# A change to a kernel

A Trainium2 kernel in raw Bass. Each change is traced through the code before it is run; then its result is given, and at the end why.

## The inputs

From the reference program:

~~~python
D_MODEL = 1024
BATCH = 1
SEQ = 256
DEPTH = 1
CTX_LEN = 256
GRID_W = 64
D_CONV = 1024
CONV_W = 3
N_Q_HEADS = 8
N_KV_HEADS = 2
HEAD_DIM = 128
GROUP = N_Q_HEADS // N_KV_HEADS
ROPE_THETA = 10000.0
D_FF = 2816
Q_BLOCK = 128
EPS = 1e-6
N_MOD = 9
Q_W = N_Q_HEADS * HEAD_DIM
KV_W = N_KV_HEADS * HEAD_DIM
PIECE_WIDTHS = (D_CONV, D_CONV, D_CONV, Q_W, KV_W, KV_W, 2 * D_MODEL)
D_IN = int(sum(PIECE_WIDTHS))
SPLITS = tuple(int(s) for s in np.cumsum(PIECE_WIDTHS)[:-1])
N_HEADS = 8
HEAD_DIM_2 = 64
N_KV = 2
GROUP_2 = N_HEADS // N_KV
ROT_DIM = HEAD_DIM_2 // 4
ROPE_THETA_2 = 500000.0
CMP_BLOCK = 32
CMP_STRIDE = 16
CMP_HIDDEN = 4 * HEAD_DIM_2
SEL_BLOCK = 64
SEL_TOPK = 16
WINDOW = 512
N_NSA_BRANCHES = 3
ATTN_WIDTH = N_HEADS * HEAD_DIM_2
KV_WIDTH = N_KV * HEAD_DIM_2
POOL_WIDTH = 512
POOL_WINDOWS = (2, 4, 8, 16)
POOL_GROUP = POOL_WIDTH // len(POOL_WINDOWS)
D_FF_2 = 4 * D_MODEL
IN_WIDTH = sum(IN_SIZES)
NEG_INF = -1e30
FORCE_SCORE = 1e4
def setup_inputs(seed=0):
    out = dict(first_inputs(seed))
    for name, value in second_inputs(seed + 1).items():
        if name != "x":
            out[name + "_2"] = value
    return out
def setup_inputs(seed=0):
    import zlib
    import numpy as np
    out = dict(_drawn_inputs(seed))
    spreads = {}
    factors = {'ctx': 5.715,
     'norm1_g': 3.085,
     'norm3_g': 3.623,
     'q_norm_g': 8.0,
     'k_norm_g': 8.0,
     'cmp_pe_k_2': 64.0,
     'cmp_pe_v_2': 8.0}
    for name, (base, spread) in spreads.items():
        noise = np.random.default_rng([zlib.crc32(name.encode()), seed]).standard_normal(out[name].shape)
        drawn = base * np.exp(spread * noise) if base else spread * noise
        out[name] = __import__('jax').numpy.asarray(drawn.astype(out[name].dtype))
    for name, factor in factors.items():
        out[name] = (out[name] * factor).astype(out[name].dtype)
    return out
~~~

## The kernel

This version passes the check below. Parts that the changes do not touch are left out, as marked.

~~~python
import itertools
from contextlib import ExitStack
import concourse.bass as bass
from concourse import mybir
F32 = mybir.dt.float32
F32R = mybir.dt.float32r
ACT = mybir.ActivationFunctionType
ALU = mybir.AluOpType
AX_X = mybir.AxisListType.X
ds = bass.ds
P = 128
D = 1024
KD = D // P
S = 256
CTX = 256
NB = S + CTX
# ... lines 17 to 22 stand in the diff
GROUP = HQ // HKV
C_BG, C_CG, C_VC = 0, D, 2 * D
C_Q = 3 * D
# ... lines 26 to 28 left out
N_MOD = 9
MOD_TILES = N_MOD * KD
# ... lines 31 to 36 stand in the diff
MOD_BANKS = (0, 1, 2, 0, 1, 2, 0)
MOD_COLS = KD * MOD_ROWS
# ... lines 39 to 53 left out
K_ID, K_EPS, K_R1, K_R2 = 0, P, P + 1, 2 * P + 1
# ... lines 55 to 60 left out
K_END = K_SUM + 32
V_C, V_N1, V_N2, V_N3, V_F1, V_MIX, V_MLP, V_F2 = 0, *(KD * i for i in range(2, 9))
# ... lines 63 to 66 left out
V_BM = V_KG + 1
# ... lines 68 to 81 left out
UNITS = _n
SLOT = KD * 2 * P
HALF = SLOT // 2
LANDED = 16
CMP_PIECES = 8
SWAP_BANKS = (2, 3, 0, 3)
def program(nc, a, out):
    with ExitStack() as ctx:
        def sb(name, shape, dt=F32):
            return ctx.enter_context(nc.sbuf_tensor(name, shape, dt))
        def sem(name):
            return ctx.enter_context(nc.semaphore(name))
        raw = sb("raw", [P, 2, SLOT])
# ... lines 95 to 98 left out
        x_hi = sb("x_hi", [P, KD, NB], F32R)
        x_lo = sb("x_lo", [P, KD, NB], F32R)
        h_hi = sb("h_hi", [P, KD, NB], F32R)
        h_lo = sb("h_lo", [P, KD, NB], F32R)
        sq = sb("sq", [P, KD, NB])
        s1 = sb("s1", [P, 2, NB])
        t1 = sb("t1", [P, 2, NB])
        scr = sb("scr", [P, 4 * D])
        cst = sb("cst", [P, K_END])
        ones = sb("ones", [P, P])
# ... lines 109 to 114 stand in the diff
        turned = sb("turned", [P, MOD_COLS])
        mods = sb("mods", [P, MOD_TILES, 2])
        am = sb("am", [P, 3, KD, 2])
        gate_half = sb("gate_half", [P, 2, KD, 2])
        var = sb("var", [P, 2 * TT])
        one_of_group = sb("one_of_group", [P, 2])
# ... lines 121 to 142 left out
        ps_u = ctx.enter_context(nc.psum_tensor("ps_u", [P, 4, 512], F32))
        ps_a = ctx.enter_context(nc.psum_tensor("ps_a", [P, 4, 512], F32))
        sq_flat = sq[:].rearrange("p k n -> p (k n)")
        bm = vec[:, V_BM:V_BM + MOD_TILES]
# ... lines 147 to 151 left out
        mod_slots = (wide_scr[:, 0, :], wide_scr[:, 1, :], scr[:, 0:SLOT], scr[:, SLOT:2 * SLOT])
# ... lines 153 to 171 left out
        cmp_v = s1[:, 0, :].rearrange("p (l g c) -> p l g c", l=CS, g=G2)
        cmp_in = (cmp_k, cmp_v)
        g_feat = s1[0:3 * H2, 1, 0:S]
        hid_parts = q_cur
# ... lines 176 to 181 stand in the diff
        q2 = x[:, 0:4, S:NB]
        r_mix = u_pad[:, 0:S]
# ... lines 184 to 190 left out
        ident = cst[:, K_ID:K_ID + P]
# ... lines 192 to 197 left out
        def vcol(v, m):
            return vec[:, v + m:v + m + 1] if isinstance(m, int) else vec[:, ds(m + v, 1)]
        def segs(n):
            return [(0, slice(0, S))] if n == S else [(0, slice(0, S)), (1, slice(S, NB))]
        vec_landed = sem("vectors_landed")
        x_landed = [sem("tokens_landed0"), sem("tokens_landed1")]
        ident_landed = sem("identity_landed")
        cst_landed = sem("constants_landed")
        late = sem("late_landed")
        raw_landed = [sem("raw_landed0"), sem("raw_landed1")]
        mod_landed = [sem(f"mod_landed{i}") for i in range(4)]
# ... lines 209 to 212 left out
        drained = sem("unit_drained")
        mod_done = sem("mod_unit_done")
        mod_added = sem("mod_products_added")
        mod_summed = sem("mod_chunk_summed")
        mod_turned = sem("mod_turned")
        ones_ready = sem("ones_ready")
        vec_ready = sem("vec_ready")
        pad_ready = sem("silu_pad_ready")
        sq_ready = sem("squares_ready")
        sq_sums = sem("squares_summed")
# ... lines 223 to 226 left out
        first_added = sem("first_tile_of_pair_added")
        rb_done = sem("rstd_spread")
# ... lines 229 to 234 stand in the diff
        shift_ready = sem("shift_columns_ready")
        shift_rows = sem("shift_times_weights_done")
        shift_copied = sem("shift_rows_copied")
# ... lines 238 to 241 left out
        mods_ready = sem("mods_ready")
        scale_ready = sem("scale_ready")
# ... lines 244 to 337 left out
        def _(sp):
            def load(pr, k, kcs):
                sp.wait_ge(l_ready, 4 * pr + (2 * k + 2))
                cols = slice(0, kcs * 2 * P)
                sp.dma_start(raw[:, k % 2, cols], a["stream"][2 * pr + k, :, cols]).then_inc(raw_landed[k % 2], LANDED)
            def units(first, count, kcs=KD):
                with sp.Fori(0, count // 2) as p:
                    for j in range(2):
                        load(p, first + j, kcs)
                if count % 2:
                    load(0, first + count - 1, kcs)
            def run(first, end):
# ... lines 350 to 368 stand in the diff
            sp.wait_ge(shift_rows, 1)
            for n in range(MOD_RIDE):
                load(0, 2 + n, KD)
# ... lines 372 to 375 left out
            def late_cmp_weights():
                for c in range(2):
                    sp.dma_start(cmp_w[1][:, c, :], a["cmp_w"][2 + c]).then_inc(cmp_landed[1], 16)
            run(FIRST["ffn2"], FIRST["ffn2"] + 4)
            sp.wait_ge(drained, FIRST["wout"] + 2)
            for piece in range(CMP_PIECES):
                load(0, FIRST["ffn2"] + 4 + piece, KD)
                cols = slice(piece * 2 * SLOT // CMP_PIECES % SLOT, piece * 2 * SLOT // CMP_PIECES % SLOT + 2 * SLOT // CMP_PIECES)
                c = piece * 2 // CMP_PIECES
                sp.dma_start(cmp_w[0][:, c, cols], a["cmp_w"][c, :, cols]).then_inc(cmp_landed[0], 16)
# ... lines 386 to 388 left out
            sp.wait_ge(stat_done, 4)
            late_cmp_weights()
            run(FIRST["kcvc"] + 4, UNITS)
            for i in range(4):
                chunks = slice(2 * i, 2 * i + 2)
                sp.wait_ge(x_normed, 2 * i + 2)
                sp.dma_start(out[:, chunks, :], x[:, chunks, 0:S]).then_inc(stored, 16)
            sp.wait_ge(stored, 16 * 4)
# ... lines 397 to 407 stand in the diff
            for g in range(HKV):
                with pool.Fori(0, 2) as p:
                    for j in range(2):
                        k = FIRST["conv"] + 4 * g + j
                        if j == 0:
                            pool.wait_ge(drained, FIRST["gates"] + 2 + GROUP * (g + 1))
# ... lines 414 to 416 left out
            def pool_group(i):
# ... lines 418 to 424 left out
                width, step = 1, 0
                bufs = (s1[:, 0, :], s1[:, 1, :])
                while width < w:
                    dst, lo = bufs[step % 2], 2 * width - 1
# ... lines 429 to 435 left out
                cnt = cst[:, K_CNT + i * PAD:K_CNT + (i + 1) * PAD]
                pool.tensor_tensor(res[:, 0:PAD], sums_w[:, PAD:2 * PAD], cnt, ALU.mult)
                pool.tensor_scalar(res[:, PAD:S], sums_w[:, 2 * PAD:PAD + S], 1.0 / w, None, ALU.mult)\
# ... lines 439 to 445 stand in the diff
            pool.memset(kc_st.bitcast(F32), 0.0).then_inc(k2_zeroed, 1)
            for r in range(4):
# ... lines 448 to 452 left out
                pool_group(r)
            sums(4, S)
# ... lines 455 to 464 stand in the diff
                act.activation(w_hi[:, k % 2, cols], raw[:, k % 2, cols], ACT.Copy).then_inc(h_ready, 1)
            def splits(pr, k):
                split(pr, k, 0)
                split(pr, k, 1)
            def done(pr, k):
                act.wait_ge(halves_done, 4 * pr + (2 * k + 6))
            def bank(k, t, n=S):
                return ps_u[:, 2 * (k % 2) + t, 0:n]
            act.wait_ge(vec_landed, 16)
            act.wait_ge(pad_ready, 1)
            for i in range(2):
                act.activation(sc_pad[:, :, i], vec[:, V_C + i * KD:V_C + (i + 1) * KD], ACT.Silu).then_inc(pad_ready, 1)
            def token_squares(half):
                for kc in range(4 * half, 4 * half + 4):
                    act.wait_ge(x_landed[half], 16)
                    act.activation(sq[:, kc, :], x[:, kc, :], ACT.Square).then_inc(sq_ready, 1)
            def prepare_root():
                act.activation(table[:], eps, ACT.Sqrt)
            def roots(n, tiles, width=D):
                act.wait_ge(stat_done, n + 1)
                act.activation(root[:, 0:tiles], ps_a[:, 3, 0:tiles], ACT.Sqrt, bias=eps, scale=1.0 / width)\
                   .then_inc(root_done, 1)
            def norm_hi(i, n, shift):
# ... lines 488 to 493 stand in the diff
                                             bias=mods[:, shift * KD + kc, s:s + 1])
                    ins.then_inc(xh_ready, 1)
            def squares(pr, k, m, n, early=None):
                for t in range(2):
                    if t == 0 and early is not None:
                        act.wait_ge(first_added, early)
                    else:
                        act.wait_ge(drained, 2 * pr + (k + 3))
                    act.activation(sq[:, m + t, 0:n], x[:, m + t, 0:n], ACT.Square).then_inc(sq_ready, 1)
            def out_parts(k, m, dst, gain, early):
                split(0, k + 2, 1)
                for t in range(2):
# ... lines 506 to 509 left out
                    act.activation(dst[:, m + t, :], x[:, m + t, 0:S], ACT.Identity, scale=gain(m + t)).then_inc(xh_ready, 1)
                if m < KD - 2:
                    split(0, k + 3, 0)
                for t in range(2):
                    act.activation(sq[:, m + t, 0:S], x[:, m + t, 0:S], ACT.Square).then_inc(sq_ready, 1)
            def out_step(pr, k0, i, n, early, last=True, more=True):
# ... lines 516 to 519 left out
                if last and i == 3:
                    squares(pr, k0 + 2, 4, n)
                    if more:
                        split(pr, k0 + 5, 0)
# ... lines 524 to 540 stand in the diff
                b = 2 * (k % 2)
                act.activation(s1[:, j, :].rearrange("p (t n) -> p t n", t=2), ps_u[:, b:b + 2, S:NB], ACT.Copy).then_inc(lo_copied, 1)
            def split_ahead(pr, k):
                split(pr, k + 3, 0)
            def swiglu(base, count, n):
                def slab(pr, k, c, chunks, last, lead=0):
                    def inner(p, j, biased=False):
                        split(pr + p, k + j + 2, 0)
# ... lines 549 to 557 stand in the diff
                        act.wait_ge(prod_done, c + 2 * p + (j + 1))
                        act.activation(h_hi[:, 2 * p + j, 0:n], t1[:, j, 0:n], ACT.Copy).then_inc(hh_done, 1)
                        split(pr + p, k + j + 2, 1)
                    if lead:
                        inner(0, 0, biased=True)
                        inner(0, 1)
                        act.dma_start(cst[:, K_R1:K_END], a["consts"][:, K_R1:K_END]).then_inc(cst_landed, 16)
# ... lines 565 to 845 left out
        def _(dve):
# ... lines 847 to 858 left out
            def split(pr, k, half):
                if half == 0:
                    dve.wait_ge(drained, 2 * pr + k)
                cols = slice(half * HALF, (half + 1) * HALF)
                dve.wait_ge(h_ready, 4 * pr + (2 * k + half + 1))
                dve.tensor_tensor(w_lo[:, k % 2, cols], raw[:, k % 2, cols], w_hi[:, k % 2, cols].bitcast(F32),
                                  ALU.subtract).then_inc(l_ready, 1)
            def splits(pr, k):
                split(pr, k, 0)
                split(pr, k, 1)
            def done(pr, k):
                dve.wait_ge(halves_done, 4 * pr + (2 * k + 6))
            def bank(k, t, n=S):
# ... lines 872 to 881 stand in the diff
                for kc in range(2):
                    for v in range(2):
# ... lines 884 to 887 left out
                        else:
                            dve.wait_ge(mod_added, 4 * n + 2 * kc + v - 1)
# ... lines 890 to 899 stand in the diff
                dve.tensor_tensor(mods[:, cols, :], turned_cols, bm[:, cols].unsqueeze(2).broadcast_to([P, KD, 2]), ALU.add)\
                   .then_inc(mods_ready, 1)
                dve.wait_ge(mods_ready, c + 1)
            def scale_of(i, chunk, v):
                dve.scalar_tensor_tensor(am[:, i, :, :], mods[:, chunk * KD:(chunk + 1) * KD, :], 1.0,
                                         vec[:, v:v + KD].unsqueeze(2).broadcast_to([P, KD, 2]), ALU.add, ALU.mult)\
                   .then_inc(scale_ready, 1)
            def gates_of(i, chunk):
                dve.tensor_scalar(gate_half[:, i, :, :], mods[:, chunk * KD:(chunk + 1) * KD, :], 0.5, None, ALU.mult)\
                   .then_inc(gate_ready, 1)
# ... lines 910 to 916 stand in the diff
                        spread_cols = slice(at + cols.start, at + cols.stop)
# ... lines 918 to 926 stand in the diff
                        hi = x_hi[:, kc, cols].bitcast(F32)
                        dst = x_hi[:, kc, S:NB] if beside else x_lo[:, kc, cols]
                        ins = dve.scalar_tensor_tensor(dst, sq[:, kc, cols],
                                                       mods[:, shift * KD + kc, s:s + 1], hi, ALU.add, ALU.subtract)
                    ins.then_inc(xl_ready, 1)
                z(0)
# ... lines 933 to 951 stand in the diff
                return lambda kc, s: vcol(v, kc)
            def add_out(pr, k, m, n, gate, b=None, first=False):
                done(pr, k)
# ... lines 955 to 964 left out
                ins.then_inc(drained, 1)
# ... lines 966 to 993 left out
            def out_parts(n, k, m, gate, dst, hi, gain):
# ... lines 995 to 997 left out
                for t in range(2):
                    dve.wait_ge(xh_ready, 8 * n + m + t + 1)
                    dve.scalar_tensor_tensor(dst[:, m + t, :], x[:, m + t, 0:S], gain(m + t),
                                             hi[:, m + t, :].bitcast(F32), ALU.mult, ALU.subtract).then_inc(xl_ready, 1)
                if m < KD - 2:
# ... lines 1003 to 1024 stand in the diff
                def gate(m, s):
                    return gate_half[:, i, m, s:s + 1]
                def pair(pr, k, c, m, j, biased=False):
                    split(pr, k + 2, 0)
                    if biased:
                        dve.wait_ge(shift_summed, 1)
                        dve.tensor_copy(first_bias, ps_a[:, 3, S:S + 4]).then_inc(bias_ready, 1)
                    dve.wait_ge(silu_done, c + 1)
# ... lines 1033 to 1045 stand in the diff
                    split(pr, k + 2, 0)
                    dve.wait_ge(silu_done, c + 1)
                    dve.tensor_tensor(t1[:, j, 0:S], s1[:, j, 0:S], s1[:, j, S:NB], ALU.mult).then_inc(prod_done, 1)
                    dve.wait_ge(hh_done, c + 1)
                    dve.tensor_tensor(h_hi[:, m, S:NB], t1[:, j, 0:S], h_hi[:, m, 0:S].bitcast(F32), ALU.subtract).then_inc(drained, 1)
# ... lines 1051 to 1058 left out
                if n == NB:
                    at = 0
                    for chunks in SLABS:
                        for u in range(chunks + 4):
                            if u < chunks:
                                pair(0, base + at + u, count + u, u, u % 2, biased=at + u == 0)
                            else:
                                if u == chunks and at == 0:
                                    dve.wait_ge(gate_ready, 1)
                                out_step(0, base + at + chunks, u - chunks, n, gate, chunks == SLABS[2])
                            if at + u < MOD_SUMMED:
# ... lines 1070 to 1076 stand in the diff
                                    scale_of(1, 4, V_N2)
                                if c == 5:
                                    scale_of(2, 7, V_N3)
# ... lines 1080 to 1088 left out
                else:
# ... lines 1090 to 1093 left out
                    split(0, base + 24 + SLABS[2] + 2, 0)
                    for o in range(4):
# ... lines 1096 to 1105 stand in the diff
            for t in range(HKV):
                dve.wait_ge(k_squared, t + 1)
                ins = dve.tensor_scalar(k_all[:, t, :], bank(k, t, NB), vcol(V_KG, 0), None, ALU.mult)
                ins.then_inc(drained if t else k_gained, 1)
# ... lines 1110 to 1113 left out
            dve.tensor_copy(v_feat[:, 1, :], bank(k + 1, 1, NB)).then_inc(drained, 1)
# ... lines 1115 to 1376 left out
            def scaled(h, r, g):
                dve.wait_ge(exp_done, 2 * HQ + h + 1)
                dve.tensor_tensor(sc_c[:], sc_c[:], cmul, ALU.mult).then_inc(cmp_steps, 1)
                dve.wait_ge(cmp_steps, 2 * h + 1)
                dve.tensor_reduce(total2[:, :, 0], sc_c[:], AX_X, ALU.add).then_inc(cmp_steps, 1)
                dve.wait_ge(cmp_steps, 2 * h + 2)
                dve.tensor_scalar(total2[:], total2[:], 1e-30, None, ALU.max).then_inc(coef_steps, 1)
                dve.wait_ge(coef_steps, 3 * h + 1)
                dve.reciprocal(inv2[:], total2[:]).then_inc(coef_steps, 1)
                dve.wait_ge(coef_steps, 3 * h + 2)
                dve.tensor_tensor(inv2[:], inv2[:], g_head[:, :, :, r + 4 * g], ALU.mult).then_inc(coef_steps, 1)
                dve.wait_ge(coef_steps, 3 * h + 3)
                for qt, rows in ((0, probs_lo), (1, probs_hi)):
                    for b in range(2):
                        dve.tensor_scalar(rows[:, b, :], rows[:, b, :], inv2[:, qt, b + 1:b + 2], None, ALU.mult)
                for qt in range(TT):
                    ins = dve.tensor_scalar(pc[:, qt, 0:NC], sc_c[:, qt, :], inv2[:, qt, 0:1], None, ALU.mult)
                ins.then_inc(p_ready, 1)
# ... lines 1395 to 1454 left out
            def relu2(pr, k, c, summed, last, made):
                for u in range(4):
# ... lines 1457 to 1467 left out
                    else:
# ... lines 1469 to 1471 left out
                        for t in range(2):
# ... lines 1473 to 1475 left out
                            ins.then_inc(drained if t else last_lo, 1)
# ... lines 1477 to 1483 left out
            dve.wait_ge(rb_done, 6)
# ... lines 1485 to 1487 left out
        @block.tensor
        def _(pe):
# ... lines 1490 to 1499 stand in the diff
                        ins = pe.matmul(ps_a[:, 3, t:t + 1], sq[:, kc, t * P:(t + 1) * P], ones[:, 0:1],
                                        start=(kc == first and t == 0), stop=(kc == last and t == tiles - 1))
                if kc == last:
                    ins.then_inc(stat_done, 1)
# ... lines 1504 to 1509 left out
            def spread(n, tiles):
                pe.wait_ge(recip_done, n + 1)
                for t in range(tiles):
                    ins = pe.matmul(ps_a[:, 2, t * P:(t + 1) * P], rstd[:, t:t + 1].broadcast_to([P, P]), ident, start=True, stop=True)
                ins.then_inc(rb_done, 1)
# ... lines 1515 to 1517 left out
            def mod(u, b, quarter, slot, landed, free):
                pe.wait_ge(mod_landed[slot], landed)
                if quarter == 0 and free:
                    pe.wait_ge(mod_turned, free)
                for kc in range(2):
                    for g in range(P // MOD_ROWS):
                        rows = slice(g * MOD_ROWS, (g + 1) * MOD_ROWS)
                        lo = (kc * (P // MOD_ROWS) + g) * MOD_COLS
                        ins = pe.matmul(ps_a[rows, b, 0:MOD_COLS], sc_pad[:, 2 * quarter + kc, :], mod_slots[slot][:, lo:lo + MOD_COLS],
                                        start=(quarter == 0 and kc == 0), stop=(quarter == MOD_QUARTERS - 1 and kc == 1))
# ... lines 1528 to 1534 stand in the diff
                        ins = pe.matmul(ps_a[rows, MOD_BANKS[c], 0:MOD_COLS], one_col[:, v, :],
                                        mod_sums[:, c % 2, v, g * MOD_COLS:(g + 1) * MOD_COLS], start=(v == 0), stop=(v == 1))
                ins.then_inc(mod_summed, 1)
            def unit(pr, k, operand, n=S, kcs=KD, ready=None, b=None, lag=2, parts=1, wide=False):
                pe.wait_ge(drained, 2 * pr + (k + 3 - lag))
                b = k % 2 if b is None else b
                span = kcs // parts
                for i in range(kcs):
# ... lines 1543 to 1547 left out
                    for t in range(2):
                        dst = ps_u[:, 2 * b + t, part * n:(part + 1) * n]
                        lo = i * 2 * P + t * P
# ... lines 1551 to 1565 left out
            def beside(rows):
# ... lines 1567 to 1569 left out
            def both_h(kc, t):
                cols = slice(t * S, (t + 1) * S)
# ... lines 1572 to 1576 left out
            def swiglu(base, i, n):
                def slab(s, pr, k, chunks):
# ... lines 1579 to 1581 left out
                    for o in range(4):
# ... lines 1583 to 1585 left out
                        else:
                            unit(pr, k + chunks + o, beside(h_hi), S, chunks, ready=ready, wide=True)
                if n == NB:
                    for k, chunks in ((0, SLABS[0]), (12, SLABS[1]), (24, SLABS[2])):
# ... lines 1590 to 1595 stand in the diff
                                unit(0, base + k + o, from_x(n), n, ready=normed(i))
# ... lines 1597 to 1605 left out
            def keep_busy_front(n):
                for _ in range(n):
# ... lines 1608 to 1633 stand in the diff
                    g = kc % 4
                    ins = pe.matmul(ps_a[32 * g:32 * g + 32, 3, 0:S], shift_pad[:, kc, :], raw[:, k % 2, 2 * P * kc:2 * P * (kc + 1)],
# ... lines 1636 to 1642 stand in the diff
                                        start=True, stop=True)
                    ins.then_inc(shift_summed, 1)
# ... lines 1645 to 1651 stand in the diff
            keep_busy(2)
            spread(1, 4)
            keep_busy(4)
            k = FIRST["k"]
# ... lines 1656 to 1662 stand in the diff
                    ins = pe.matmul(ps_a[:, 1, at:at + 1], s1[:, t, c * P:(c + 1) * P], ones[:, 0:1], start=True, stop=True)
# ... lines 1664 to 1668 left out
            def q_stat(i):
                pe.wait_ge(q_squared, 2 * i + 2)
                for h in range(2 * i, 2 * i + 2):
                    for t in range(TT):
                        at = 16 + TT * h + t
# ... lines 1674 to 1972 left out
        for half in range(2):
# ... lines 1974 to 2000 left out
def lay_out(i):
# ... lines 2002 to 2007 left out
    stream = np.zeros((UNITS, P, SLOT), f)
# ... lines 2009 to 2024 left out
    w_mod, w_in, w_in2 = i["w_mod"][0], i["w_in"][0], i["w_in_2"][0]
# ... lines 2026 to 2045 left out
    for m in range(0, KD, 2):
        cols = [slice((m + j) * P, (m + j + 1) * P) for j in range(2)]
# ... lines 2048 to 2050 left out
    for s in range(SLABS2):
        for o in range(4):
            wide(i["w_ff1_2"][0], s * 8 * P + o * 2 * P)
        for o in range(4):
# ... lines 2055 to 2061 stand in the diff
    vectors = np.concatenate([feature_major(i[name]) for name in (
        "c", "c_ctx", "norm1_g", "norm2_g", "norm3_g", "final_g", "norm_mix_2", "norm_mlp_2", "norm_final_2", "conv_w",
# ... lines 2064 to 2083 left out
~~~

## The check

Each version is built for the chip and then run in the instruction-level simulator with its race detector on. The run must end, and the outputs must be finite and agree with the reference within bounds. A version can fail by a data race, a semaphore race, a deadlock, NaN or inf, wrong values, a read of memory that it has not written, or a refusal by the build. The simulator fills memory that was never written with NaN and refuses most reads of bytes that still belong to an earlier tile.

## Change 1, to the kernel above

~~~diff
--- before.py
+++ after.py
@@ -17,6 +17,7 @@
 TT = S // P
 EPS = 1e-6
 SUMMED = KD - 2
+ADDED = (KD, SUMMED, SUMMED, 1, SUMMED, SUMMED)
 D_FF = 2816
 SLABS = (8, 8, 6)
 HQ, HKV, HD = 8, 2, 128
@@ -31,6 +32,7 @@
 MOD_ORDER = (1, 0, 2, 3, 4, 5, 6, 7, 8)
 MOD_QUARTERS = 4
 MOD_FRONT = 2 * MOD_QUARTERS
+PIECE = KD * P
 MOD_RIDE = N_MOD * MOD_QUARTERS - MOD_FRONT
 MOD_SUMMED = MOD_RIDE
 MOD_ROWS = 32
@@ -109,6 +111,7 @@
         vec = sb("vec", [P, V_END])
         late_w = sb("late_w", [P, L_END])
         gg = sb("gg", [P, KD])
+        scale_one = sb("scale_one", [P, KD])
         sq_gain = sb("sq_gain", [P, KD, 2])
         sc_pad = sb("sc_pad", [P, KD, MOD_ROWS])
         one_col = sb("one_col", [P, 2, MOD_ROWS])
@@ -176,6 +179,8 @@
         shift_pad = q_cur[:, 0, :].rearrange("p (k c) -> p k c", k=KD)
         shift_parts = q_cur[:, 1, :]
         first_bias = var[:]
+        piece_parts = turned[:].rearrange("p (i c) -> p i c", i=2)
+        r_first = s1[:, 1, :]
         gate_parts = q_cur[:, 1, :]
         sum_parts = cst[:, K_SUM:K_SUM + G2 * NCP]
         cmp_w = (wide_scr[:], sq[:].rearrange("p (c k) n -> p c (k n)", c=2))
@@ -229,6 +234,12 @@
         z_ready = sem("z_ready")
         xh_ready = sem("x_hi_ready")
         xl_ready = sem("x_lo_ready")
+        half_landed = sem("first_unit_half_landed")
+        piece_done = sem("scale_piece_multiplied")
+        piece_copied = sem("scale_piece_copied")
+        piece_summed = sem("scale_piece_summed")
+        r_first_ready = sem("first_rstd_copied")
+        first_scaled = sem("first_unit_times_rstd")
         scaled_hi = sem("unshifted_x_hi_ready")
         scaled_lo = sem("unshifted_x_lo_ready")
         group_steps = sem("one_of_group_steps")
@@ -350,19 +361,30 @@
                 units(first, end - first)
             def mod_load(u, slot):
                 sp.dma_start(mod_slots[slot], a["mods"][u]).then_inc(mod_landed[slot], LANDED)
+            sp.dma_start(vec[:], a["vectors"]).then_inc(vec_landed, 16)
+            sp.dma_start(cst[:, 0:K_R1], a["consts"][:, 0:K_R1]).then_inc(ident_landed, 16)
             for i in range(2):
                 sp.dma_start(x[:, 4 * i:4 * i + 4, :], a["tokens"][:, 4 * i:4 * i + 4, :]).then_inc(x_landed[i], 16)
-            for u in range(4):
-                if u == 3:
-                    load(0, 0, KD)
-                mod_load(u, u)
+            def piece_load(j):
+                cols = slice(j % 2 * PIECE, (j % 2 + 1) * PIECE)
+                sp.dma_start(mod_slots[j // 2][:, cols], a["mods"][j // 2, :, cols]).then_inc(mod_landed[j // 2], LANDED)
+            def first_half(i, landed):
+                cols = slice(i * HALF, (i + 1) * HALF)
+                sp.dma_start(raw[:, 0, cols], a["stream"][0, :, cols]).then_inc(landed, LANDED)
+            piece_load(0)
+            first_half(0, half_landed)
+            for j in range(1, 4):
+                piece_load(j)
+            first_half(1, raw_landed[0])
+            for j in range(4, KD):
+                piece_load(j)
             for u in range(4, MOD_FRONT):
-                sp.wait_ge(mod_done, u - 3)
+                sp.wait_ge(piece_done, 2 * (u - 3))
                 mod_load(u, u - 4)
             load(0, 1, KD)
             def riding_load(n):
                 if n < 4:
-                    sp.wait_ge(mod_done, MOD_FRONT + n - 3)
+                    sp.wait_ge(mod_done, n + 1)
                 else:
                     sp.wait_ge(mod_added, 4 * (n - 3))
                 mod_load(MOD_FRONT + n, n % 4)
@@ -397,11 +419,11 @@
         @block.gpsimd
         def _(pool):
             def sums(n, width):
-                made = n if n < 3 else n - 1
-                for kc in range(1, SUMMED):
+                made = sum(ADDED[0:n]) - n
+                for kc in range(1, ADDED[n]):
                     pool.wait_ge(sq_ready, KD * n + kc + 1)
                     if kc > 1:
-                        pool.wait_ge(sq_sums, (SUMMED - 1) * made + kc - 1)
+                        pool.wait_ge(sq_sums, made + kc - 1)
                     pool.tensor_tensor(sq[:, 0, 0:width], sq[:, 0, 0:width], sq[:, kc, 0:width], ALU.add).then_inc(sq_sums, 1)
             sums(0, NB)
             sums(1, NB)
@@ -439,7 +461,7 @@
                     .then_inc(pool_steps, 6 - step)
                 pool.wait_ge(pool_steps, first + 7)
                 pool.tensor_tensor(pooled[:, i, :], res[:, 0:S], p_pad[:, PAD:PAD + S], ALU.subtract).then_inc(pooled_ready, 1)
-            pool.wait_ge(sq_sums, 3 * (SUMMED - 1))
+            pool.wait_ge(sq_sums, sum(ADDED[0:4]) - 4)
             pool.wait_ge(stat_done, 4)
             pool.memset(h_lo[:, 6:8, :].bitcast(F32), 0.0).then_inc(k2_zeroed, 1)
             pool.wait_ge(k2_zeroed, 1)
@@ -455,10 +477,10 @@
             sums(5, S)
         @block.scalar
         def _(act):
-            act.dma_start(vec[:], a["vectors"]).then_inc(vec_landed, 16)
-            act.dma_start(cst[:, 0:K_R1], a["consts"][:, 0:K_R1]).then_inc(ident_landed, 16)
             def split(pr, k, half):
-                if half == 0:
+                if half == 0 and isinstance(pr, int) and pr + k == 0:
+                    act.wait_ge(half_landed, LANDED)
+                elif half == 0 or (isinstance(pr, int) and pr + k == 0):
                     act.wait_ge(raw_landed[k % 2], LANDED * pr + LANDED * (k // 2 + 1))
                 act.wait_ge(halves_done, 4 * pr + (2 * k + half + 1))
                 cols = slice(half * HALF, (half + 1) * HALF)
@@ -488,6 +510,8 @@
                 for kc in range(KD):
                     if i == 0:
                         act.wait_ge(halves_done, 5 + kc // 4)
+                        if kc in (2, 4):
+                            split(0, 1, kc // 2 - 1)
                     act.wait_ge(z_ready, 8 * i + kc + 1)
                     for s, cols in segs(n):
                         ins = act.activation(x_hi[:, kc, cols], sq[:, kc, cols], ACT.Identity,
@@ -524,17 +548,26 @@
                     squares(pr, k0 + 3, 6, n, early)
                 elif more:
                     splits(pr, k0 + i + 2)
+            def first_hi(kc):
+                act.wait_ge(scale_ready, kc + 1)
+                for s, cols in segs(NB):
+                    ins = act.activation(x_hi[:, kc, cols], x[:, kc, cols], ACT.Identity, scale=am[:, 0, kc, s:s + 1])
+                ins.then_inc(scaled_hi, 1)
             token_squares(0)
             token_squares(1)
+            split(0, 0, 0)
+            first_hi(0)
             act.wait_ge(ident_landed, 16)
             prepare_root()
+            for kc in range(1, 4):
+                first_hi(kc)
+            split(0, 0, 1)
+            for kc in range(4, 6):
+                first_hi(kc)
             roots(0, 4)
-            splits(0, 0)
-            for kc in range(KD):
-                act.wait_ge(z_ready, kc + 1)
-                act.activation(x_hi[:, kc, :], sq[:, kc, :], ACT.Copy).then_inc(scaled_hi, 1)
-            splits(0, 1)
-            act.wait_ge(mods_ready, 2)
+            for kc in range(6, KD):
+                first_hi(kc)
+            act.wait_ge(mods_ready, 1)
             norm_hi(0, NB, 0)
             def copy_lo(pr, k, j):
                 done(pr, k)
@@ -549,9 +582,10 @@
                         done(pr + p, k + j)
                         if biased:
                             act.activation(table[:], eps, ACT.Silu)
+                            act.wait_ge(first_scaled, 2)
                             act.wait_ge(bias_ready, 1)
                             for s, cols in segs(n):
-                                ins = act.activation(s1[:, j, cols], bank(k + j, 0, n)[:, cols], ACT.Silu, bias=first_bias[:, s:s + 1])
+                                ins = act.activation(s1[:, j, cols], s1[:, j, cols], ACT.Silu, bias=first_bias[:, s:s + 1])
                             ins.then_inc(silu_done, 1)
                         else:
                             act.activation(s1[:, j, 0:n], bank(k + j, 0, n), ACT.Silu).then_inc(silu_done, 1)
@@ -872,10 +906,11 @@
                 return ps_u[:, 2 * (k % 2) + t, 0:n]
             dve.wait_ge(vec_landed, 16)
             dve.tensor_tensor(gg[:], vec[:, V_F1:V_F1 + KD], vec[:, V_MIX:V_MIX + KD], ALU.mult).then_inc(vec_ready, 1)
+            dve.tensor_scalar(scale_one[:], bm[:, KD:2 * KD], 1.0, None, ALU.add).then_inc(vec_ready, 1)
             turned_cols = turned[:].rearrange("p (t c) -> p t c", c=MOD_ROWS)[:, :, 0:2]
             def mod_products(n):
                 chunk, quarter = divmod(n, MOD_QUARTERS)
-                dve.wait_ge(mod_landed[n % 4], LANDED * (n // 4 + 3))
+                dve.wait_ge(mod_landed[n % 4], LANDED * (n // 4 + 4))
                 if quarter == 0 and chunk >= 2:
                     dve.wait_ge(mod_summed, chunk - 1)
                 w = mod_slots[n % 4].rearrange("p (k c) -> p k c", k=2)
@@ -890,10 +925,10 @@
                             ins = dve.scalar_tensor_tensor(total_v, w[:, kc, :], by, total_v, ALU.mult, ALU.add)
                         ins.then_inc(mod_added, 1)
             def modulation(c, chunk, b):
-                if c < 2:
-                    dve.wait_ge(mod_done, MOD_QUARTERS * (c + 1))
+                if c < 1:
+                    dve.wait_ge(mod_done, MOD_QUARTERS)
                 else:
-                    dve.wait_ge(mod_summed, c - 1)
+                    dve.wait_ge(mod_summed, c)
                 dve.transpose(turned[:], ps_a[:, b, 0:MOD_COLS]).then_inc(mod_turned, 1)
                 dve.wait_ge(mod_turned, c + 1)
                 cols = slice(chunk * KD, (chunk + 1) * KD)
@@ -910,7 +945,7 @@
             def spread(n, tiles):
                 dve.wait_ge(root_done, n + 1)
                 dve.reciprocal(rstd[:, 0:tiles], root[:, 0:tiles]).then_inc(recip_done, 1)
-            def norm_lo(n, i, width, scale, shift, at=0, between=None, beside=False):
+            def norm_lo(n, i, width, scale, shift, at=0, beside=False):
                 dve.wait_ge(rb_done, n + 1)
                 def z(kc):
                     for s, cols in segs(width):
@@ -918,9 +953,6 @@
                         ins = dve.scalar_tensor_tensor(sq[:, kc, cols], x[:, kc, cols], scale(kc, s), ps_a[:, 2, spread_cols],
                                                        ALU.mult, ALU.mult)
                     ins.then_inc(z_ready, 1)
-                def scaled(kc):
-                    dve.wait_ge(scaled_hi, kc + 1)
-                    dve.tensor_tensor(x_lo[:, kc, :], sq[:, kc, :], x_hi[:, kc, :].bitcast(F32), ALU.subtract).then_inc(scaled_lo, 1)
                 def lo(kc):
                     dve.wait_ge(xh_ready, 8 * i + kc + 1)
                     for s, cols in segs(width):
@@ -933,19 +965,7 @@
                 for kc in range(KD):
                     if kc + 1 < KD:
                         z(kc + 1)
-                    if between is None:
-                        lo(kc)
-                    else:
-                        scaled(kc)
-                        if kc == 2:
-                            split(0, 0, 1)
-                if between is not None:
-                    between()
-                    for kc in range(KD):
-                        lo(kc)
-                        if kc == 3:
-                            dve.wait_ge(shift_rows, 1)
-                            dve.tensor_copy(shift_parts, ps_a[:, 3, 0:S]).then_inc(shift_copied, 1)
+                    lo(kc)
             def modulated(i, scale):
                 return lambda kc, s: am[:, i, kc, s:s + 1]
             def plain(v):
@@ -1003,22 +1023,70 @@
                     split(0, k + 3, 0)
                 else:
                     split(0, k + 2, 1)
-            dve.wait_ge(vec_ready, 1)
+            dve.wait_ge(vec_ready, 2)
             dve.wait_ge(ident_landed, 16)
-            dve.tensor_tensor(one_of_group[:], ident[:, 0:2], ident[:, 32:34], ALU.add).then_inc(group_steps, 1)
-            for g in (2, 3):
-                dve.wait_ge(group_steps, g - 1)
-                dve.tensor_tensor(one_of_group[:], one_of_group[:], ident[:, 32 * g:32 * g + 2], ALU.add).then_inc(group_steps, 1)
-            spread(0, 4)
+            dve.tensor_reduce(one_of_group[:], ident.rearrange("p (g c) -> p c g", g=4)[:, 0:2, :], AX_X, ALU.add).then_inc(group_steps, 1)
+            def piece_copy(j):
+                dve.wait_ge(piece_done, j + 1)
+                dve.tensor_copy(piece_parts[:, j % 2, :], ps_a[:, 0, j % 2 * P:(j % 2 + 1) * P]).then_inc(piece_copied, 1)
+            def piece_scale(j):
+                dve.wait_ge(piece_summed, j + 1)
+                dve.tensor_scalar(am[:, 0, j, :], ps_a[:, 0, S + 2 * j:S + 2 * j + 2], scale_one[:, j:j + 1], vcol(V_N1, j),
+                                  ALU.add, ALU.mult).then_inc(scale_ready, 1)
+            def first_lo(kc):
+                dve.wait_ge(scaled_hi, kc + 1)
+                for s, cols in segs(NB):
+                    ins = dve.scalar_tensor_tensor(x_lo[:, kc, cols], x[:, kc, cols], am[:, 0, kc, s:s + 1],
+                                                   x_hi[:, kc, cols].bitcast(F32), ALU.mult, ALU.subtract)
+                ins.then_inc(scaled_lo, 1)
+            def first_z(kc):
+                for s, cols in segs(NB):
+                    ins = dve.scalar_tensor_tensor(sq[:, kc, cols], x[:, kc, cols], am[:, 0, kc, s:s + 1], r_first[:, cols],
+                                                   ALU.mult, ALU.mult)
+                ins.then_inc(z_ready, 1)
+            def shifted_lo(kc):
+                dve.wait_ge(xh_ready, kc + 1)
+                for s, cols in segs(NB):
+                    ins = dve.scalar_tensor_tensor(x_lo[:, kc, cols], sq[:, kc, cols], mods[:, kc, s:s + 1],
+                                                   x_hi[:, kc, cols].bitcast(F32), ALU.add, ALU.subtract)
+                ins.then_inc(xl_ready, 1)
+            piece_copy(0)
+            piece_scale(0)
+            piece_copy(1)
             split(0, 0, 0)
-            modulation(0, 1, 0)
-            scale_of(0, 1, V_N1)
-            dve.wait_ge(scale_ready, 1)
-            def shift():
-                modulation(1, 0, 1)
-                dve.tensor_copy(shift_pad[:, :, 0:2], mods[:, 0:KD, :]).then_inc(shift_ready, 1)
-                splits(0, 1)
-            norm_lo(0, 0, NB, modulated(0, 1), 0, between=shift)
+            for kc in range(KD):
+                first_lo(kc)
+                if kc + 1 < KD:
+                    piece_scale(kc + 1)
+                if kc + 2 < KD:
+                    piece_copy(kc + 2)
+                if kc == 2:
+                    split(0, 0, 1)
+                if kc == 4:
+                    spread(0, 4)
+            dve.wait_ge(rb_done, 1)
+            dve.tensor_copy(r_first, ps_a[:, 2, :]).then_inc(r_first_ready, 1)
+            dve.wait_ge(r_first_ready, 1)
+            for kc in range(3):
+                first_z(kc)
+            modulation(0, 0, 1)
+            dve.tensor_copy(shift_pad[:, :, 0:2], mods[:, 0:KD, :]).then_inc(shift_ready, 1)
+            for kc in range(KD):
+                shifted_lo(kc)
+                if kc + 3 < KD:
+                    first_z(kc + 3)
+                if kc == 0:
+                    split(0, 1, 0)
+                if kc == 2:
+                    split(0, 1, 1)
+                if kc == 1:
+                    dve.wait_ge(shift_rows, 1)
+                    dve.tensor_copy(shift_parts, ps_a[:, 3, 0:S]).then_inc(shift_copied, 1)
+            done(0, 0)
+            dve.tensor_tensor(s1[:, 0, :], bank(0, 0, NB), r_first, ALU.mult).then_inc(first_scaled, 1)
+            dve.tensor_tensor(t1[:, 0, :], bank(0, 1, NB), r_first, ALU.mult).then_inc(first_scaled, 1)
+            dve.wait_ge(first_scaled, 2)
+            dve.drain().then_inc(drained, 1)
             dve.memset(sq_gain[:, :, 0], 1.0)
             dve.tensor_tensor(sq_gain[:, :, 1], vec[:, V_F1:V_F1 + KD], vec[:, V_F1:V_F1 + KD], ALU.mult)
             def swiglu(base, count, n, i):
@@ -1033,13 +1101,15 @@
                     if biased:
                         dve.wait_ge(bias_ready, 1)
                         for s, cols in segs(n):
-                            ins = dve.scalar_tensor_tensor(t1[:, j, cols], bank(k, 1, n)[:, cols], first_bias[:, 2 + s:3 + s],
+                            ins = dve.scalar_tensor_tensor(t1[:, j, cols], t1[:, j, cols], first_bias[:, 2 + s:3 + s],
                                                            s1[:, j, cols], ALU.add, ALU.mult)
                         ins.then_inc(prod_done, 1)
                     else:
                         dve.tensor_tensor(t1[:, j, 0:n], s1[:, j, 0:n], bank(k, 1, n), ALU.mult).then_inc(prod_done, 1)
                     dve.wait_ge(hh_done, c + 1)
-                    dve.tensor_tensor(h_lo[:, m, 0:n], t1[:, j, 0:n], h_hi[:, m, 0:n].bitcast(F32), ALU.subtract).then_inc(drained, 1)
+                    ins = dve.tensor_tensor(h_lo[:, m, 0:n], t1[:, j, 0:n], h_hi[:, m, 0:n].bitcast(F32), ALU.subtract)
+                    if not biased:
+                        ins.then_inc(drained, 1)
                     split(pr, k + 2, 1)
                 def pair_wide(pr, k, c, m, j):
                     sum_halves(k, j, c - 21)
@@ -1070,7 +1140,7 @@
                                 mod_products(at + u)
                             c, behind = divmod(at + u - 2, MOD_QUARTERS)
                             if behind == MOD_QUARTERS - 1 and 0 <= c < MOD_SUMMED // MOD_QUARTERS:
-                                modulation(2 + c, 2 + c, MOD_BANKS[c])
+                                modulation(1 + c, 2 + c, MOD_BANKS[c])
                                 if c == 0:
                                     gates_of(0, 2)
                                 if c == 2:
@@ -1096,10 +1166,10 @@
                         out_parts(3, base + 24 + SLABS[2] + o, 2 * o, gate, x_lo[:, :, S:NB], x_hi[:, :, S:NB], lambda m: gg[:, m:m + 1])
             swiglu(FIRST["ffn1"], 0, NB, 0)
             spread(1, 4)
-            dve.wait_ge(scale_ready, 2)
+            dve.wait_ge(scale_ready, KD + 1)
             norm_lo(1, 1, NB, modulated(1, 4), 3)
             split(0, FIRST["k"] + 1, 1)
-            dve.wait_ge(scale_ready, 3)
+            dve.wait_ge(scale_ready, KD + 2)
             dve.wait_ge(gate_ready, 2)
             k = FIRST["k"]
             split(0, k + 2, 0)
@@ -1490,10 +1560,9 @@
             def turn(dst, src, n=P):
                 return pe.transpose(dst, src, ident[0:n, 0:n])
             def stat_rows(n, tiles, rows, first, last):
-                made = n if n < 3 else n - 1
                 for kc in rows:
                     if kc == 0:
-                        pe.wait_ge(sq_sums, (SUMMED - 1) * (made + 1))
+                        pe.wait_ge(sq_sums, sum(ADDED[0:n + 1]) - (n + 1))
                     else:
                         pe.wait_ge(sq_ready, KD * n + kc + 1)
                     for t in range(tiles):
@@ -1528,7 +1597,7 @@
                 ins.then_inc(mod_done, 1)
             def mod_sum(c):
                 pe.wait_ge(mod_added, 4 * MOD_QUARTERS * (c + 1))
-                pe.wait_ge(mod_turned, c if c >= 3 else 2)
+                pe.wait_ge(mod_turned, c - 1 if c >= 3 else 1)
                 for v in range(2):
                     for g in range(P // MOD_ROWS):
                         rows = slice(g * MOD_ROWS, (g + 1) * MOD_ROWS)
@@ -1590,6 +1659,9 @@
                         for o in range(chunks + 4):
                             if k + o == 0:
                                 unit(0, base, from_x(n), n, ready=scaled)
+                                front_mod(MOD_FRONT - 1)
+                                keep_busy_front(4)
+                                times_shift(0)
                             elif k + o == 1:
                                 unit(0, base + 1, from_x(n), n, ready=normed_and_summed)
                             elif o < chunks:
@@ -1608,26 +1680,46 @@
                     pe.matmul(ps_u[:, 3, 0:P], ones[:], ones[:], start=True, stop=True)
             pe.drain().then_inc(halves_done, 4)
             pe.wait_ge(ones_ready, 1)
-            keep_busy_front(31)
+            keep_busy_front(24)
             pe.wait_ge(ones_ready, 6)
             pe.wait_ge(pad_ready, 3)
             def front_mod(u):
-                mod(u, u // MOD_QUARTERS, u % MOD_QUARTERS, u % 4, LANDED * (u // 4 + 1), 0)
-            front_mod(0)
-            stat_rows(0, 4, range(SUMMED, KD), SUMMED, 0)
-            front_mod(1)
-            stat_rows(0, 4, (0,), SUMMED, 0)
-            front_mod(2)
-            spread(0, 4)
-            keep_busy_front(4)
-            front_mod(3)
-            keep_busy_front(9)
+                mod(u, u // MOD_QUARTERS, u % MOD_QUARTERS, u % 4, LANDED * 3, 0)
+            def scale_piece(j):
+                slot, at = j // 2, j % 2 * PIECE
+                pe.wait_ge(mod_landed[slot], LANDED * (j % 2 + 1))
+                if j > 1:
+                    pe.wait_ge(piece_copied, j - 1)
+                for kc in range(KD):
+                    g = kc % 4
+                    ins = pe.matmul(ps_a[32 * g:32 * g + 32, 0, j % 2 * P:(j % 2 + 1) * P], sc_pad[:, kc, :],
+                                    mod_slots[slot][:, at + kc * P:at + (kc + 1) * P], start=(kc < 4), stop=(kc >= KD - 4))
+                ins.then_inc(piece_done, 1)
+            def piece_sum(j):
+                pe.wait_ge(piece_copied, j + 1)
+                if j == 0:
+                    pe.wait_ge(group_steps, 1)
+                pe.matmul(ps_a[:, 0, S + 2 * j:S + 2 * j + 2], piece_parts[:, j % 2, :], one_of_group[:], start=True, stop=True)\
+                  .then_inc(piece_summed, 1)
+            scale_piece(0)
+            keep_busy_front(1)
+            piece_sum(0)
+            scale_piece(1)
+            keep_busy_front(1)
+            piece_sum(1)
+            scale_piece(2)
             def scaled(kc):
-                if 1 <= kc <= MOD_QUARTERS:
-                    front_mod(MOD_QUARTERS + kc - 1)
+                if kc + 3 < KD:
+                    scale_piece(kc + 3)
+                if kc + 2 < KD:
+                    piece_sum(kc + 2)
+                if kc == 2:
+                    stat_rows(0, 4, (0,), 0, 0)
+                if kc == 4:
+                    spread(0, 4)
+                if kc >= 5:
+                    front_mod(MOD_QUARTERS + kc - 5)
                 pe.wait_ge(scaled_lo, kc + 1)
-                if kc == 6:
-                    times_shift(0)
             def times_shift(k):
                 pe.wait_ge(shift_ready, 1)
                 for kc in range(KD):
@@ -1636,7 +1728,7 @@
                                     start=(kc < 4), stop=(kc >= KD - 4))
                 ins.then_inc(shift_rows, 1)
             def normed_and_summed(kc):
-                if kc == 2:
+                if kc == 4:
                     pe.wait_ge(shift_copied, 1)
                     for t in range(2):
                         ins = pe.matmul(ps_a[:, 3, S + 2 * t:S + 2 * t + 2], shift_parts[:, t * P:(t + 1) * P], one_of_group[:],
@@ -1645,7 +1737,7 @@
                 pe.wait_ge(xl_ready, kc + 1)
             swiglu(FIRST["ffn1"], 0, NB)
             pe.wait_ge(cst_landed, 16)
-            pe.wait_ge(mod_turned, N_MOD)
+            pe.wait_ge(mod_turned, N_MOD - 1)
             stat_sums(1, 4)
             keep_busy(3)
             stat_rest(1, 4)
@@ -1656,7 +1748,7 @@
             unit(0, k, from_x(NB), NB, ready=normed(1))
             unit(0, k + 1, from_x(NB), NB)
             pe.wait_ge(k_squared, 2)
-            pe.wait_ge(mod_turned, N_MOD)
+            pe.wait_ge(mod_turned, N_MOD - 1)
             for t in range(HKV):
                 for c in range(4):
                     at = 8 + 4 * t + c
@@ -2055,7 +2147,8 @@
             wide(i["w_ff2_2"][0], o * 2 * P, 8 * s)
     quarters = [np.asarray(w_mod)[q * 2 * P:(q + 1) * 2 * P, c * D:(c + 1) * D].reshape(2, P, KD, P // MOD_ROWS, MOD_ROWS)
                 .transpose(1, 0, 3, 2, 4).reshape(P, SLOT) for c in MOD_ORDER for q in range(MOD_QUARTERS)]
-    mods = np.stack(quarters).astype(f)
+    scale = np.asarray(w_mod)[:, D:2 * D].reshape(KD, P, KD, P).transpose(1, 2, 0, 3).reshape(P, MOD_QUARTERS, SLOT)
+    mods = np.concatenate([scale.transpose(1, 0, 2), np.stack(quarters[MOD_QUARTERS:])]).astype(f)
     cmp_w = np.concatenate([np.asarray(i[name][0]).reshape(2, 2, CS // 2, DH, CH).transpose(1, 0, 3, 2, 4).reshape(2, P, SLOT)
                             for name in ("cmp_k_w1_2", "cmp_v_w1_2")])
     pe = np.concatenate([np.tile(np.asarray(i[name][0]).T, (2, 1)) for name in ("cmp_pe_k_2", "cmp_pe_v_2")], axis=1)
~~~

### Trace

1. Hunks in order.
- Constants: `ADDED` and `PIECE` (1024 columns).
- Buffers: `scale_one` [P,8] is new; `piece_parts` aliases `turned`, `r_first` aliases `s1[:,1,:]`. Six semaphores are new.
- SP: `vec` and `cst` loads move here. Eight `piece_load(j)` go to `mod_slots[j//2]` on `mod_landed[j//2]`, and unit 0 loads in halves. Waits for u=4..7 become `piece_done`.
- Pool: `sums` counts by `ADDED`.
- ACT: `first_hi`, a new split order, and a biased Silu in place on `s1`.
- DVE: `piece_copy`, `piece_scale`, `first_lo`, `first_z`, `shifted_lo`, an early `drain` that increments `drained`, and renumbered modulations.
- PE: `scale_piece` and `piece_sum` in `ps_a` bank 0, and a later `times_shift`.
- Host: the first four `mods` units hold the scale chunk by output piece.

2. Layout. `scale` is reshaped to (kc, p, j, c) and transposed to (p, j, kc, c). Slot j//2 then holds two pieces of 8*128 = 1024 columns, and PE reads `at + kc * P`. `quarters[4:]` begins with chunk 0, as u=4..7 expect. `piece_sum` puts feature c on the partitions, with columns S+2j and S+2j+1. `scale_one` adds 1 to bias chunk 1. The values agree.

3. Square sums. Pool n=0 makes 7 additions and PE waits 8-1 = 7. For n=1, `made` is 7 and PE waits 14-2 = 12 = 7+5. The later pool wait is 21-4 = 17 = 7+5+5. The counts agree.

4. `mod_landed` totals. Slot 0 gets pieces 0 and 1 (16, 32), u=4 (48) and riding n=0 (64). `front_mod` waits 48 and `mod_products(0)` waits 16*4 = 64. `riding_load(0)` waits `mod_done` 1, which is now u=4. The totals agree.

5. Are the intermediate values of `mod_landed` unambiguous? SP issues `piece_load(0)`, then `first_half(0, half_landed)`, then `piece_load(1)`, with no wait between them. Both pieces do `.then_inc(mod_landed[0], LANDED)`. PE then runs `pe.wait_ge(mod_landed[slot], LANDED * (j % 2 + 1))`, which for j=0 is 16. The Trainium skill's DMA page says that a DMA posts its 16 increments from up to 16 independently finishing engines, and that with two DMAs in flight on one semaphore a wait for 16 can pass on a mixture of both. Here some engines may have finished piece 1 while another still writes piece 0. PE would then read `mod_slots[0][:, 0:1024]` unordered with its write. The same holds for slots 1 to 3 (pieces 2 and 3, 4 and 5, 6 and 7). Issue on one queue is no order of completion. No later line closes this. The first halves of unit 0 avoid it: `half_landed` and `raw_landed[0]` are separate.

6. Bank 0 of `ps_a`. After `piece_sum(0)`, PE goes straight to `scale_piece(1)`, which waits only for `mod_landed[0]` because `if j > 1` skips the other wait. DVE meanwhile runs `piece_scale(0)`, reading `ps_a[:, 0, S:S+2]` after `piece_summed` 1. PE writes columns 128..255 of the same bank on all four quadrants. Likewise `piece_copy(2)` may read while `scale_piece(3)` writes. The bytes are disjoint, but the PSUM page calls a TensorE write beside a VectorE read in one bank and quadrant a collision. Nothing orders these. This is a second finding, and it comes after the wait of step 5.

7. Accumulation flags. kc 0..3 start in quadrants 0..3 and kc 4..7 add to them. `piece_sum` and the next piece come after a closed group, so cleared bits harm nothing.

8. Deadlock in the front loop.
- PE `scaled(0)` runs `scale_piece(3)` (`piece_copied` 2) and `piece_sum(2)` (3). DVE provides copy 2 after `first_lo(0)` and `piece_scale(1)`, neither needing more of PE.
- At kc=2, DVE `split(0,0,1)` needs ACT past `first_hi(3)`, so `scale_ready` 4, which `piece_scale(3)` has given.
- At kc=4, PE waits `recip_done` 1. ACT `roots` follows `first_hi(5)` (`scale_ready` 6, given at DVE kc=4 before `spread`), and `stat_done` came in `scaled(2)`.
- At kc=7, `piece_scale` and `piece_copy` are skipped, and PE runs `front_mod(6)`. The loop ends.

9. The shift phase. `first_z` 0..2 lets ACT do kc 0 and 1, then its `split(0,1,0)`, which DVE awaits after `first_z(3)`. ACT's second split at kc=4 needs z 4, already given. PE passes `front_mod(7)`, so `mod_done` 4 frees `modulation(0, 0, 1)`. `shift_rows` comes before unit 1, and `shift_copied` is awaited only at kc=4. No cycle appears.

10. Aliases. `turned` is transposed into only after `piece_scale(7)` saw `piece_summed` 8, so every `piece_parts` read is over. `r_first` is read last by the two `first_scaled` products, and ACT waits `first_scaled` 2 before pair 1 overwrites `s1[:,1,:]`. `x_hi` is rewritten after `halves_done` 5 or 6.

11. `drained` comes early for pair 0, before `h_lo[:,0]`. The first out unit, unit 8, waits `drained` 9, which implies a later pair whose write follows on DVE. That closes.

12. Modulation counts. `modulation(1+c)` waits `mod_summed` 1+c. `mod_sum(3)` waits `mod_turned` 2, meaning bank 0 of sum 0 has been turned. For c<3, `mod_turned` 1 covers bank 1. `scale_ready` reaches KD+1 at `scale_of(1)`. These agree.

13. Weighing. The arithmetic and wait chains hold. Two places lack order: the shared `mod_landed[j//2]` with two loads in flight, and bank 0 shared by PE and DVE. The semaphore is met first, at PE's first piece, and its ambiguity does not depend on timing. A bank-level conflict would follow if the detector counts disjoint columns. A pass remains possible if completions on one queue are treated as ordered. The forecast is a semaphore race.

Verdict before the run: it fails with a semaphore race (chance of passing: 36 in 100).

### Result

The version failed with a semaphore race.

~~~text
SemaphoreRace: PE (I-5256) waits for semaphore $108 mod_landed0 >= 16, which can be met by SP (I-56) (incremented it to 16) and also by SP (I-58) (incremented it to 32): on hardware the wait may pass after either.
~~~

## Trying a fix

Step 5 found this fault: SP's I-56 and I-58 are likely `piece_load(0)` and `piece_load(1)`, both raising `mod_landed0`, while PE's I-5256 waits for 16. Slots 1 to 3 share it. Each odd piece needs its own semaphore; later `mod_landed` totals fall by 16.

~~~diff
--- before.py
+++ after.py
@@ -236,4 +236,5 @@
         xl_ready = sem("x_lo_ready")
         half_landed = sem("first_unit_half_landed")
+        odd_landed = [sem(f"odd_piece_landed{i}") for i in range(4)]
         piece_done = sem("scale_piece_multiplied")
         piece_copied = sem("scale_piece_copied")
@@ -368,5 +369,6 @@
             def piece_load(j):
                 cols = slice(j % 2 * PIECE, (j % 2 + 1) * PIECE)
-                sp.dma_start(mod_slots[j // 2][:, cols], a["mods"][j // 2, :, cols]).then_inc(mod_landed[j // 2], LANDED)
+                landed = odd_landed if j % 2 else mod_landed
+                sp.dma_start(mod_slots[j // 2][:, cols], a["mods"][j // 2, :, cols]).then_inc(landed[j // 2], LANDED)
             def first_half(i, landed):
                 cols = slice(i * HALF, (i + 1) * HALF)
@@ -911,5 +913,5 @@
             def mod_products(n):
                 chunk, quarter = divmod(n, MOD_QUARTERS)
-                dve.wait_ge(mod_landed[n % 4], LANDED * (n // 4 + 4))
+                dve.wait_ge(mod_landed[n % 4], LANDED * (n // 4 + 3))
                 if quarter == 0 and chunk >= 2:
                     dve.wait_ge(mod_summed, chunk - 1)
@@ -1685,8 +1687,8 @@
             pe.wait_ge(pad_ready, 3)
             def front_mod(u):
-                mod(u, u // MOD_QUARTERS, u % MOD_QUARTERS, u % 4, LANDED * 3, 0)
+                mod(u, u // MOD_QUARTERS, u % MOD_QUARTERS, u % 4, LANDED * 2, 0)
             def scale_piece(j):
                 slot, at = j // 2, j % 2 * PIECE
-                pe.wait_ge(mod_landed[slot], LANDED * (j % 2 + 1))
+                pe.wait_ge((odd_landed if j % 2 else mod_landed)[slot], LANDED)
                 if j > 1:
                     pe.wait_ge(piece_copied, j - 1)
~~~

Each piece wait now counts one load. On `mod_landed[0]` the increments are piece 0 to 16, u=4 to 32 behind `piece_done` 2, and riding n=0 to 48 behind `mod_done` 1, which match the new waits. Four more semaphores are allocated. The bank 0 overlap of step 6 remains and would show next if the detector orders PSUM by bank; its columns are disjoint, so a pass is likelier. Chance of passing: 66 in 100.

The patched version failed with a data race.

~~~text
PsumBankConflict: PSUM bank conflict (core 0): PE WRITE(ps_a) and the earlier DVE READ(ps_a) both use PSUM bank 4, partitions 0-31, and nothing orders them: the earlier instruction is DVE instruction #16 and engine PE is only synchronized with DVE instructions through #15. Two engines may not access one 2048-byte PSUM bank within the same 32-partition quadrant at the same time, reads included and whether or not their bytes overlap (here partitions 0-127 on DVE and 0-31 on PE): the bank is one single-ported RAM per partition and the hardware does not arbitrate. On trn2 the NEFF runs to completion and NRT reports TRAINIUM_NC_ERROR_TYPE_PSUM_COLLISION (NRT_EXEC_COMPLETED_WITH_ERR, code 1004), a colliding read can return corrupted data and a colliding Activation or DVE write is mostly dropped; measured for every pairing of a PE write, an Activation read or write and a DVE read or write in one block, clean across quadrants and across banks. Order the two with a semaphore wait, or put them on different banks. (neuron-cc's scheduler fences such pairs, in a pass concourse does not run; Tile 
~~~

### A second try, on top of the first

The first try's fault is gone; the collision it hid, step 6's, now shows, in a message cut at its end. PE's write on partitions 0-31 is a 32-row matmul of `scale_piece`; bank 4 is bank 0 of `ps_a`. `piece_sum(0)` waits for `piece_copied` 1, likely DVE #15; the next DVE instruction, likely #16, is `piece_scale(0)`, reading that bank. `scale_piece(1)` awaits no later DVE step. `scale_piece(3)` beside `piece_copy(2)` repeats the slip. The change set it off by putting both pieces and all sums in one bank. Alternate pieces need banks 0 and 1, and the sums need a third: `ps_u` bank 2, unused until unit 1. Waits in place of banks would cost the overlap the change wants.

~~~diff
--- before.py
+++ after.py
@@ -1031,8 +1031,8 @@
             def piece_copy(j):
                 dve.wait_ge(piece_done, j + 1)
-                dve.tensor_copy(piece_parts[:, j % 2, :], ps_a[:, 0, j % 2 * P:(j % 2 + 1) * P]).then_inc(piece_copied, 1)
+                dve.tensor_copy(piece_parts[:, j % 2, :], ps_a[:, j % 2, 0:P]).then_inc(piece_copied, 1)
             def piece_scale(j):
                 dve.wait_ge(piece_summed, j + 1)
-                dve.tensor_scalar(am[:, 0, j, :], ps_a[:, 0, S + 2 * j:S + 2 * j + 2], scale_one[:, j:j + 1], vcol(V_N1, j),
+                dve.tensor_scalar(am[:, 0, j, :], ps_u[:, 2, 2 * j:2 * j + 2], scale_one[:, j:j + 1], vcol(V_N1, j),
                                   ALU.add, ALU.mult).then_inc(scale_ready, 1)
             def first_lo(kc):
@@ -1695,5 +1695,5 @@
                 for kc in range(KD):
                     g = kc % 4
-                    ins = pe.matmul(ps_a[32 * g:32 * g + 32, 0, j % 2 * P:(j % 2 + 1) * P], sc_pad[:, kc, :],
+                    ins = pe.matmul(ps_a[32 * g:32 * g + 32, j % 2, 0:P], sc_pad[:, kc, :],
                                     mod_slots[slot][:, at + kc * P:at + (kc + 1) * P], start=(kc < 4), stop=(kc >= KD - 4))
                 ins.then_inc(piece_done, 1)
@@ -1702,5 +1702,5 @@
                 if j == 0:
                     pe.wait_ge(group_steps, 1)
-                pe.matmul(ps_a[:, 0, S + 2 * j:S + 2 * j + 2], piece_parts[:, j % 2, :], one_of_group[:], start=True, stop=True)\
+                pe.matmul(ps_u[:, 2, 2 * j:2 * j + 2], piece_parts[:, j % 2, :], one_of_group[:], start=True, stop=True)\
                   .then_inc(piece_summed, 1)
             scale_piece(0)
~~~

`scale_piece(j)` waits for `piece_copied` j-1, the last read of its bank. `piece_sum(j)` waits for `piece_copied` j+1, and that copy follows `piece_scale(j-1)` on DVE. `front_mod(4)` takes bank 1 after `piece_copied` 8. `times_shift` waits for `shift_ready`, behind every `piece_scale`, before unit 1 takes `ps_u` bank 2. Unit 0 holds banks 0 and 1, `keep_busy_front` bank 3. A later conflict or wrong values could still have been hidden, but the printed order shows none. Chance of passing: 77 in 100.

The patched version passed the check.

The last run confirms that both faults are gone under the check; the patched version was not run on a chip. The two patches cure the faults and add no wait: odd pieces have their own semaphores, and PE and DVE use separate banks or are ordered by `piece_copied`. No overlap is given up. None of the four bank edits was tested alone. "Likely" for DVE #15 and #16 rests partly on left-out lines.

## Why change 1 failed

By the Trainium skill's DMA page, a load's 16 increments come from up to 16 engines that finish independently, so two loads in flight can mix. Before the change each front slot took one load, and the next waited for `mod_done`.

By its PSUM page, two engines may not access one bank and quadrant at once, disjoint columns included. Before the change the front chunks had banks 0 and 1, and `mod_sum` rewrote neither before `mod_turned` 2.

A chip would be harmed by both: PE could multiply columns of `mod_slots[0]` that have not landed, and a colliding DVE read can return wrong data. The DMA page reports stale partitions from the first pattern on trn2.

The trace in hindsight. The forecast was right. Step 5 decided the first run, with the semaphore and the wait of 16 that the message names. Step 6 decided the second: the detector does order PSUM by bank, which step 13 had left as a condition. The patched version, which passed, keeps the counts of steps 3 and 12. Step 11 rests partly on left-out lines, since the `lag` and `ready` of the out units are not printed.

The first try's forecast weighed step 6 too lightly. Disjoint columns do not help, because the bank and quadrant decide.

To carry over. When loads that can be in flight together raise one semaphore, a wait for a partial total does not say which of them landed. Give each load that is awaited separately its own semaphore, wait for the full total, or order the later load behind the wait or behind the earlier load's completion. When two engines use PSUM, check their order by bank and quadrant, not by columns.
